# A change to a kernel

A Trainium2 kernel in Tile for eight cores. Each change is traced through the code before it is run; then its result is given, and at the end why.

## The inputs

From the reference program:

~~~python
D_MODEL = 1024
BATCH = 1
SEQ = 512
DEPTH = 1
MIX_WIDTH = D_MODEL
SGU_WIDTH = MIX_WIDTH // 2
SGU_HEADS = 4
SGU_HEAD_DIM = SGU_WIDTH // SGU_HEADS
SGU_CHUNK = 128
RET_WIDTH = MIX_WIDTH - SGU_WIDTH
RET_HEADS = 4
RET_HEAD_DIM = RET_WIDTH // RET_HEADS
RET_CHUNK = 128
ROPE_BASE = 10000.0
IN_WIDTH = 2 * SGU_WIDTH + 4 * RET_WIDTH
IN_SPLITS = (SGU_WIDTH, 2 * SGU_WIDTH, 2 * SGU_WIDTH + RET_WIDTH,
             2 * SGU_WIDTH + 2 * RET_WIDTH, 2 * SGU_WIDTH + 3 * RET_WIDTH)
PEER_HEADS = 8
PEER_N_KEYS = 128
PEER_N_EXPERTS = PEER_N_KEYS * PEER_N_KEYS
PEER_TOPK = 16
PEER_QUERY_DIM = 256
PEER_KEY_DIM = PEER_QUERY_DIM // 2
PEER_TOKEN_BLOCK = 128
LN_EPS = 1e-5
GN_EPS = 1e-5
DEEPNORM_ALPHA = (2.0 * DEPTH) ** 0.25
DEEPNORM_BETA = (8.0 * DEPTH) ** -0.25
kernel_name = "hybrid_sgu_retention_peer_deepnorm"
_drawn_inputs = setup_float32
def setup_float32(seed: int = 0) -> dict:
    key = jax.random.key(0)
    ks = jax.random.split(key, 20)
    f32 = jnp.float32
    nrm = lambda k, shape, scale: jax.random.normal(k, shape, f32) * scale
    base_decay = jnp.asarray(np.log(2.0 ** (5.0 + np.arange(RET_HEADS)) - 1.0), f32)
    return {
        "x": jax.random.normal(ks[0], (BATCH, SEQ, D_MODEL), f32),
        "w_in": nrm(ks[1], (DEPTH, D_MODEL, IN_WIDTH), D_MODEL ** -0.5),
        "sgu_ln_w": 1.0 + nrm(ks[2], (DEPTH, SGU_WIDTH), 0.02),
        "sgu_ln_b": nrm(ks[3], (DEPTH, SGU_WIDTH), 0.02),
        "sgu_w_s": nrm(ks[4], (DEPTH, SGU_HEADS, SGU_CHUNK, SGU_CHUNK), SGU_CHUNK ** -0.5),
        "sgu_b": 1.0 + nrm(ks[5], (DEPTH, SGU_HEADS, SGU_CHUNK), 0.02),
        "ret_decay_fwd": base_decay[None] + nrm(ks[6], (DEPTH, RET_HEADS), 0.05),
        "ret_decay_bwd": base_decay[None] + nrm(ks[7], (DEPTH, RET_HEADS), 0.05),
        "ret_gn_w": 1.0 + nrm(ks[8], (DEPTH, RET_WIDTH), 0.02),
        "w_out": nrm(ks[9], (DEPTH, MIX_WIDTH, D_MODEL), DEEPNORM_BETA * MIX_WIDTH ** -0.5),
        "ln1_w": 1.0 + nrm(ks[10], (DEPTH, D_MODEL), 0.02),
        "ln1_b": nrm(ks[11], (DEPTH, D_MODEL), 0.02),
        "peer_w_q": nrm(ks[12], (DEPTH, D_MODEL, PEER_HEADS * PEER_QUERY_DIM), D_MODEL ** -0.5),
        "peer_sub_keys": nrm(ks[13], (DEPTH, PEER_HEADS, 2, PEER_N_KEYS, PEER_KEY_DIM), PEER_KEY_DIM ** -0.5),
        "peer_u": nrm(ks[14], (DEPTH, PEER_N_EXPERTS, D_MODEL), D_MODEL ** -0.5),
        "peer_v": nrm(ks[15], (DEPTH, PEER_N_EXPERTS, D_MODEL), DEEPNORM_BETA),
        "ln2_w": 1.0 + nrm(ks[16], (DEPTH, D_MODEL), 0.02),
        "ln2_b": nrm(ks[17], (DEPTH, D_MODEL), 0.02),
    }
def setup_float32(seed=0):
    import zlib
    import numpy as np
    out = dict(_drawn_inputs(seed))
    spreads = {}
    factors = {'sgu_ln_w': 3.209,
     'sgu_ln_b': 3.275,
     'sgu_b': 3.139,
     'ret_gn_w': 3.358,
     'ln2_w': 2.855,
     'ln2_b': 2.874}
    for name, (base, spread) in spreads.items():
        noise = np.random.default_rng([zlib.crc32(name.encode()), seed]).standard_normal(out[name].shape)
        drawn = base * np.exp(spread * noise) if base else spread * noise
        out[name] = __import__('jax').numpy.asarray(drawn.astype(out[name].dtype))
    for name, factor in factors.items():
        out[name] = (out[name] * factor).astype(out[name].dtype)
    return out
def setup_inputs():
    return {k: jnp.asarray(v).astype(jnp.bfloat16) for k, v in setup_float32(0).items()}
~~~

## The kernel

This version passes the check below.

~~~python
import math
import numpy as np
import ml_dtypes
from concourse import mybir
import concourse.bass as bass
BF = mybir.dt.bfloat16
FP = mybir.dt.float16
F32 = mybir.dt.float32
I32 = mybir.dt.int32
U16 = mybir.dt.uint16
Alu = mybir.AluOpType
Act = mybir.ActivationFunctionType
AX = mybir.AxisListType
ALPHA = 2.0 ** 0.25
EPS = 1e-5
NWARM = 10
GROUP = [list(range(8))]
RECTS = ((0, 1, 16), (1, 1, 8), (2, 2, 5), (4, 4, 3), (8, 8, 1))
NCAND = sum(n * b for _, n, b in RECTS)
def input_shard_spec():
    all8 = ("core_a", "core_b", "hbm")
    head = ("core_a", "core_b")
    return {
        "sgu_w_s": (None, head, None, None),
        "sgu_b": (None, head, None),
        "sgu_ln_w": (None, head),
        "sgu_ln_b": (None, head),
        "ret_decay_fwd": (None, head),
        "ret_decay_bwd": (None, head),
        "ret_gn_w": (None, head),
        "peer_w_q": (None, None, all8),
        "peer_sub_keys": (None, all8, None, None, None),
        "peer_u": (None, all8, None),
        "peer_v": (None, all8, None),
    }
def _common_table():
    eye = np.eye(128, dtype=np.float32)
    p = np.arange(128)
    fold = 0.5 * ((p[:, None] % 64) == (p[None, :] % 64)).astype(np.float32)
    m = np.arange(32)
    sel = ((p[:, None] % 16) == (m[None, :] % 16)).astype(np.float32)
    hsel = np.zeros((128, 4, 2, 32), np.float32)
    for i in range(4):
        for h in range(2):
            hsel[:, i, h, :] = p[:, None] == (64 * h + 16 * i + m % 16)[None, :]
    fold4 = 0.25 * ((p[:, None] % 32) == (p[None, :] % 32)).astype(np.float32)
    iota2 = np.tile(np.arange(128, dtype=np.int32)[None, :], (128, 2))
    parts = [
        eye.astype(ml_dtypes.bfloat16).view(np.uint16),
        eye.astype(np.float16).view(np.uint16),
        sel.astype(ml_dtypes.bfloat16).view(np.uint16),
        hsel.reshape(128, 256).astype(np.float16).view(np.uint16),
        np.ascontiguousarray(fold).view(np.uint16),
        np.ascontiguousarray(fold4).view(np.uint16),
        np.ascontiguousarray(iota2).view(np.uint16),
    ]
    return np.ascontiguousarray(np.concatenate(parts, 1))
def _parity_table():
    rows = []
    p = np.arange(128)[:, None]
    c = np.arange(384)[None, :]
    inv = 10000.0 ** (-np.arange(64, dtype=np.float32) / 64.0)
    for par in range(2):
        own = np.arange(256) + 256 * par
        oth = np.arange(256) + 256 * (1 - par)
        pos = np.concatenate([own, oth]).astype(np.float32)
        ang = inv[:, None].astype(np.float32) * pos[None, :]
        cos = np.concatenate([np.cos(ang), np.cos(ang)], 0)
        sin = np.concatenate([-np.sin(ang), np.sin(ang)], 0)
        d_own = (c - p - 128).astype(np.float32)
        d_oth = d_own + 256 * (2 * par - 1)
        mask = np.where((np.arange(8) & 1) == par, 0.25, 0.0)[None, :].repeat(128, 0)
        rows.append(np.concatenate([cos, sin, d_own, d_oth, mask], 1).astype(np.float16))
    return np.ascontiguousarray(np.stack(rows).view(np.uint16))
def kernel(tc, ins, outs):
    nc = tc.nc
    out = outs[0]
    x, w_in, w_out = ins["x"], ins["w_in"], ins["w_out"]
    V, S, G, T = nc.vector, nc.scalar, nc.gpsimd, nc.tensor
    ct_dram = nc.inline_tensor(_common_table(), "common_tab")
    pt_dram = nc.inline_tensor(_parity_table(), "parity_tab")
    from contextlib import ExitStack
    with ExitStack() as es:
        es.enter_context(tc.manual_schedule(engines={mybir.EngineType.PE, mybir.EngineType.Activation, mybir.EngineType.DVE, mybir.EngineType.Pool, mybir.EngineType.SP}))
        sb = es.enter_context(tc.sbuf_pool(name="sb", bufs=1))
        sh = es.enter_context(tc.sbuf_pool(name="sh", bufs=4))
        uvp = es.enter_context(tc.sbuf_pool(name="uvp", bufs=8))
        wk = es.enter_context(tc.sbuf_pool(name="wk", bufs=2))
        pmm = es.enter_context(tc.psum_pool(name="pmm", bufs=5))
        ptp = es.enter_context(tc.psum_pool(name="ptp", bufs=2))
        pac = es.enter_context(tc.psum_pool(name="pac", bufs=1))
        def ps(shape, dt=F32, name="mm"):
            return pmm.tile(shape, dt, tag="mm", name=name)
        stR = sb.tile([128, 8, 4], F32, name="stR")
        adst = sb.tile([128, 8, 32], FP, name="adst")
        rdst = sb.tile([128, 8, 32], FP, name="rdst")
        hTc = [sb.tile([128, 8, 256], FP, name=f"hT{c}") for c in range(2)]
        seld = sb.tile([16, 8, 192], FP, name="seld")
        gd = [sb.tile([128, 8, 256], FP, name=f"gd{i}") for i in range(4)]
        rcv = [sb.tile([128, 1024], BF, name=f"rcv{i}") for i in range(4)]
        cc = es.enter_context(tc.collective(
            replica_groups=GROUP, sems=22,
            shared_outs=[t[:] for t in [stR, adst, rdst, *hTc, seld, *gd, *rcv]]))
        sem_i = [0]
        def send(dst, src, **kw):
            s = cc.sems[sem_i[0]]
            sem_i[0] += 1
            inc = cc.remote_dma_broadcast_einops(dst, src, remote_sem=s, **kw)
            cc.wait_inc(s, inc, acquire=[dst])
        pid = nc.sync.partition_id()
        par = pid % 2
        hcol = (pid >> 1).with_bounds(min_val=0, max_val=3) * 128
        ct = sb.tile([128, 1568], U16, name="ct")
        idb = ct[:, 0:128].bitcast(BF)
        idh = ct[:, 128:256].bitcast(FP)
        sel32 = ct[:, 256:288].bitcast(BF)
        hsel = ct[:, 288:544].bitcast(FP).rearrange("p (i h m) -> p i h m", i=4, h=2)
        fold = ct[:, 544:800].bitcast(F32)
        fold4 = ct[:, 800:1056].bitcast(F32)
        ci = ct[:, 1056:1568].bitcast(I32)
        iotx = sb.tile([128, 128, 8], FP, name="iotx")
        x2 = x[0].rearrange("(h a p) d -> h p a d", h=2, p=128)
        nc.scalar.dma_start(out=ct[:], in_=ct_dram[:, :])
        xn = [sh.tile([128, 2, 1024], BF, tag="zx", name=f"xn{h}") for h in range(2)]
        nc.sync.dma_start(out=xn[0][:], in_=x2[bass.ds(par, 1)][0])
        nc.sync.dma_start(out=xn[1][:], in_=x2[bass.ds(1 - par, 1)][0])
        W = [sh.tile([128, 768], BF, tag="uw", bufs=16, name=f"W{d}") for d in range(8)]
        pt = sb.tile([128, 1800], FP, name="pt")
        dec = sb.tile([128, 2], BF, name="dec")
        nc.scalar.dma_start(out=dec[:, 0:1], in_=ins["ret_decay_fwd"][:, :].to_broadcast([128, 1]))
        nc.scalar.dma_start(out=dec[:, 1:2], in_=ins["ret_decay_bwd"][:, :].to_broadcast([128, 1]))
        for d in range(8):
            nc.sync.dma_start(
                out=W[d][:].rearrange("p (s c) -> p s c", s=6),
                in_=w_in[0, d * 128:(d + 1) * 128, :].rearrange("p (s c) -> p s c", s=6)[:, :, bass.ds(hcol, 128)])
            if d == 3:
                nc.sync.dma_start(out=pt[:], in_=pt_dram[bass.ds(par, 1)][0].bitcast(FP))
        cosT, sinT = pt[:, 0:512], pt[:, 512:1024]
        mask8 = pt[:, 1792:1800]
        wsn = sb.tile([128, 128], BF, name="wsn")
        vecs = sb.tile([128, 3, 128], BF, name="vecs")
        bs = sb.tile([128, 1], BF, name="bs")
        skn = sb.tile([128, 2, 128], BF, name="skn")
        for k, n in enumerate(("sgu_ln_w", "sgu_ln_b", "ret_gn_w")):
            nc.sync.dma_start(out=vecs[:, k, :], in_=ins[n][:, :].to_broadcast([128, 128]))
        nc.sync.dma_start(out=wsn[:], in_=ins["sgu_w_s"][0, 0])
        nc.sync.dma_start(out=bs[:], in_=ins["sgu_b"][0].rearrange("h l -> l h"))
        wo = [sh.tile([128, 2, 1024], BF, tag="wg", name=f"wo{c}") for c in range(4)]
        un = [uvp.tile([128, 2, 1024], BF, tag="uv", name=f"u{c}") for c in range(8)]
        def load_wo(c):
            nc.sync.dma_start(out=wo[c][:], in_=w_out[0, c * 256:(c + 1) * 256, :].rearrange("(k p) n -> p k n", p=128))
        uv = ins["peer_u"][0].rearrange("(e p) d -> p e d", p=128)
        vv = ins["peer_v"][0].rearrange("(e p) d -> p e d", p=128)
        def load_u(c):
            nc.sync.dma_start(out=un[c][:], in_=uv[:, c * 2:(c + 1) * 2, :])
        xo = sb.tile([128, 512], BF, name="xo")
        xa = sb.tile([128, 512], FP, name="xa")
        ln1 = sb.tile([128, 2, 512], BF, name="ln1")
        ln2 = sb.tile([128, 2, 256], BF, name="ln2")
        wq = sb.tile([128, 8, 256], BF, name="wq")
        x_r = x[0].rearrange("(p r j) d -> r p j d", p=2, r=8)
        def gate(dst, src):
            V.tensor_copy(dst, src)
        load_wo(0)
        wz = sb.tile([128, 512], BF, name="wz")
        V.memset(wz[:], 0.0)
        lnsc = sb.tile([128, 1], F32, name="lnsc")
        V.memset(lnsc[:], math.log(128.0 ** -0.5))
        mhalf = sb.tile([128, 2], F32, name="mhalf")
        V.memset(mhalf[:], -0.5)
        ceps = sb.tile([128, 2], F32, name="ceps")
        V.memset(ceps[:, 0:1], 0.0)
        V.memset(ceps[:, 1:2], EPS)
        wp = pac.tile([128, 512], F32, name="wp", tag="acc")
        def warm(n):
            for _ in range(n):
                T.matmul(wp[:], wz[:, 0:128], wz[:], start=True, stop=True)
        warm(NWARM)
        G.iota(iotx[:], [[1, 128], [0, 8]], base=0, channel_multiplier=0, allow_small_or_imprecise_dtypes=True)
        S.preload_act_table_set("natural_log_exp_and_others")
        xTt = [sh.tile([128, 4, 512], BF, tag="zx", name=f"xT{g}") for g in range(2)]
        def xTd(d, lo, n):
            return xTt[d // 4][:, d % 4, lo:lo + n]
        for a in range(4):
            for g in range(2):
                p_ = ptp.tile([128, 4, 128], BF, tag="tp", name="xtp")
                for k in range(4):
                    T.transpose(p_[:, k, :], xn[a // 2][:, a % 2, (g * 4 + k) * 128:(g * 4 + k + 1) * 128], idb)
                (V.tensor_copy if g else S.copy)(xTt[g][:, :, a * 128:(a + 1) * 128], p_[:])
            warm(2)
        dx = sb.tile([128, 2], F32, name="dx")
        V.tensor_copy(dx[:], dec[:])
        dneg = sb.tile([128, 2], F32, name="dneg")
        V.scalar_tensor_tensor(dneg[:], dx[:], -1.0, dx[:], Alu.mult, Alu.min)
        de = sb.tile([128, 2], F32, name="de")
        S.activation(de[:], dneg[:], Act.Exp)
        dl = sb.tile([128, 2], F32, name="dl")
        S.activation(dl[:], de[:], Act.Ln, bias=1.0)
        lg = sb.tile([128, 2], F32, name="lg")
        V.scalar_tensor_tensor(lg[:], dx[:], 0.0, dl[:], Alu.min, Alu.subtract)
        nlb = sb.tile([128, 1], F32, name="nlb")
        V.tensor_scalar(nlb[:], lg[:, 1:2], -1.0, None, Alu.mult)
        ex = wk.tile([128, 768], F32, name="ex", tag="sx", bufs=1)
        V.tensor_scalar(ex[:], pt[:, 1024:1792], nlb[:], None, Alu.mult)
        V.scalar_tensor_tensor(ex[:], pt[:, 1024:1792], lg[:, 0:1], ex[:], Alu.mult, Alu.min)
        Dm = sb.tile([128, 2, 384], FP, name="Dm")
        S.activation(Dm[:].rearrange("p a c -> p (a c)"), ex[:], Act.Exp, bias=lnsc[:])
        S.preload_act_table_set("gelu_and_others")
        gnw = sb.tile([128, 128], FP, name="gnw")
        rs = sb.tile([128, 2], F32, name="rs")
        t2 = sb.tile([128, 128], FP, name="t2")
        wsT = sb.tile([128, 128], BF, name="wsT")
        skT = sb.tile([128, 256], BF, name="skT")
        def w_view(d, sl):
            return W[d][:].rearrange("p (a b) -> p a b", a=3)[:, sl, :]
        nat = [ps([128, 512], name=f"nat{t}") for t in range(2)]
        kT_ps = ps([128, 512], name="kT")
        qT_ps = ps([128, 256], name="qT")
        vo_ps = ps([128, 2, 128], name="vo")
        for d in range(8):
            fl = dict(start=d == 0, stop=d == 7)
            for t in range(2):
                T.matmul(nat[t][:], xTd(d, t * 128, 128), w_view(d, slice(0, 3, 2)), **fl)
            T.matmul(kT_ps[:], W[d][:, 384:512], xTd(d, 0, 512), **fl)
            T.matmul(qT_ps[:], W[d][:, 256:384], xTd(d, 0, 256), **fl)
        for t in range(2):
            for d in range(8):
                T.matmul(vo_ps[:, t, :], xTd(d, (2 + t) * 128, 128), W[d][:, 512:640], start=d == 0, stop=d == 7)
        p_ = ptp.tile([128, 128], BF, tag="tp", name="wstp")
        T.transpose(p_[:], wsn[:], idb)
        guv = sb.tile([128, 2, 256], FP, name="guv")
        rv = sb.tile([128, 4, 128], FP, name="rv")
        th = sb.tile([128, 2, 128], FP, name="th")
        rgc = sb.tile([128, 2, 128], FP, name="rgc")
        sg = sb.tile([128, 2, 128], FP, name="sg")
        kr = sb.tile([128, 512], FP, name="kr")
        qr = sb.tile([128, 256], FP, name="qr")
        ksw = sb.tile([128, 512], FP, name="ksw")
        qsw = sb.tile([128, 256], FP, name="qsw")
        mv = sb.tile([128, 2, 2], F32, name="mv")
        st = sb.tile([128, 2, 2], F32, name="st")
        b6s = [wk.tile([128, 6], F32, name="b6") for t in range(2)]
        for t in range(2):
            S.activation(guv[:, t, :], nat[t][:, 0:256], Act.Gelu)
            V.bn_stats(b6s[t][:], guv[:, t, 128:256])
        S.copy(ksw[0:64, :], kT_ps[64:128, :])
        S.copy(ksw[64:128, :], kT_ps[0:64, :])
        S.copy(qsw[0:64, :], qT_ps[64:128, :])
        S.copy(qsw[64:128, :], qT_ps[0:64, :])
        for t in range(2):
            S.copy(rv[:, t, :], nat[t][:, 256:384])
        S.copy(rv[:, 2:4, :], vo_ps[:])
        S.copy(wsT[:], p_[:])
        for t in range(2):
            S.activation(th[:, t, :], nat[t][:, 384:512], Act.Tanh, scale=0.5)
            S.copy(rgc[:, t, :], nat[t][:, 384:512])
        for t in range(2):
            V.bn_aggr(mv[:, t, :], b6s[t][:])
        V.tensor_tensor(st[:, :, 1], mv[:, :, 0], mv[:, :, 0], Alu.mult)
        V.tensor_copy(st[:, :, 0], mv[:, :, 0])
        V.scalar_tensor_tensor(st[:, :, 1], st[:, :, 1], EPS, mv[:, :, 1], Alu.add, Alu.add)
        send(stR[:], st[:].rearrange("p a b -> p (a b)"), repeat="R p f -> S p R f")
        warm(4)
        for src, dst, sw, n in ((kT_ps, kr, ksw, 512), (qT_ps, qr, qsw, 256)):
            V.tensor_tensor(dst[:], src[:], cosT[:, 0:n], Alu.mult)
            V.tensor_tensor(sw[:], sw[:], sinT[:, 0:n], Alu.mult)
            V.tensor_tensor(dst[:], dst[:], sw[:], Alu.add)
        s_ps = []
        for m in range(4):
            p_ = ps([128, 256], name="rs_ps")
            T.matmul(p_[:], kr[:, m * 128:(m + 1) * 128], qr[:], start=True, stop=True)
            s_ps.append(p_)
        warm(4)
        for c in (1, 2, 3):
            gate(wo[c][0:1, 0, 0:1], stR[0:1, 0, 0:1])
            load_wo(c)
        for h in range(2):
            nc.sync.dma_start(out=xo[h * 64:(h + 1) * 64, :], in_=x_r[bass.ds(pid, 1)][0, :, :, h * 512:(h + 1) * 512])
        for k, n in enumerate(("ln1_w", "ln1_b")):
            for h in range(2):
                nc.sync.dma_start(out=ln1[h * 64:(h + 1) * 64, k, :], in_=ins[n][:, h * 512:(h + 1) * 512].to_broadcast([64, 512]))
        nc.sync.dma_start(out=skn[:], in_=ins["peer_sub_keys"][0, 0].rearrange("t n k -> n t k"))
        load_u(0)
        stm = sb.tile([128, 8, 4], F32, name="stm")
        V.tensor_tensor(stm[:], stR[:], mask8.unsqueeze(2).to_broadcast([128, 8, 4]), Alu.mult)
        sts = sb.tile([128, 2, 2], F32, name="sts")
        V.tensor_reduce(sts[:].rearrange("p a b -> p (a b)"), stm[:].rearrange("p r f -> p f r"), AX.X, Alu.add)
        svar = sb.tile([128, 2], F32, name="svar")
        V.tensor_tensor(svar[:], sts[:, :, 0], sts[:, :, 0], Alu.mult)
        V.tensor_tensor(svar[:], sts[:, :, 1], svar[:], Alu.subtract)
        def rstd(name, var, n):
            r = sb.tile([128, n], F32, name=name)
            G.tensor_tensor(r[:], var, mhalf[:, 0:n], Alu.pow)
            return r
        gw = sb.tile([128, 2, 128], FP, name="gw")
        gc = sb.tile([128, 2, 128], FP, name="gc")
        bc2 = lambda ap: ap.unsqueeze(1).to_broadcast([128, 2, 128])
        G.tensor_tensor(gw[:], guv[:, :, 0:128], bc2(vecs[:, 0, :]), Alu.mult)
        srs = rstd("srs", svar[:], 2)
        V.tensor_scalar(gnw[:], vecs[:, 2, :], 0.5, None, Alu.mult)
        sd = sb.tile([128, 4, 256], FP, name="sd")
        for m in range(4):
            lo = 128 - 128 * (m % 2)
            V.tensor_tensor(sd[:, m, :], s_ps[m][:], Dm[:, m // 2, lo:lo + 256], Alu.mult)
        xh = sb.tile([128, 2, 128], FP, name="xh")
        for t in range(2):
            V.tensor_scalar(xh[:, t, :], guv[:, t, 128:256], sts[:, t, 0:1], srs[:, t:t + 1], Alu.subtract, Alu.mult)
        V.tensor_reduce(rs[:, 0:1], wsn[:], AX.X, Alu.add)
        V.tensor_copy(rs[:, 1:2], bs[:])
        V.tensor_scalar(t2[:], vecs[:, 1, :], rs[:, 0:1], rs[:, 1:2], Alu.mult, Alu.add)
        G.tensor_tensor(sg[:], th[:], rgc[:], Alu.mult)
        G.tensor_tensor(sg[:], sg[:], rgc[:], Alu.add)
        G.tensor_tensor(sg[:], sg[:], bc2(gnw[:]), Alu.mult)
        G.tensor_tensor(gc[:], guv[:, :, 0:128], bc2(t2[:]), Alu.mult)
        o_ps = ps([128, 2, 128], name="o_ps")
        for t in range(2):
            for m in range(4):
                T.matmul(o_ps[:, t, :], sd[:, m, t * 128:(t + 1) * 128], rv[:, m, :], start=m == 0, stop=m == 3)
        pm = ps([128, 256], name="pm")
        T.matmul(pm[:], wsT[:], xh[:].rearrange("p t c -> p (t c)"), start=True, stop=True)
        warm(6)
        mvr = sb.tile([128, 2, 2], F32, name="mvr")
        b6s = [wk.tile([128, 6], F32, name="b6r") for t in range(2)]
        for t in range(2):
            V.bn_stats(b6s[t][:], o_ps[:, t, :])
        for t in range(2):
            V.bn_aggr(mvr[:, t, :], b6s[t][:])
        rv2 = sb.tile([128, 2], F32, name="rv2")
        V.tensor_scalar(rv2[:], mvr[:, :, 1], EPS, None, Alu.add)
        rr = rstd("rr", rv2[:], 2)
        on = sb.tile([128, 2, 128], FP, name="on")
        for t in range(2):
            V.scalar_tensor_tensor(on[:, t, :], o_ps[:, t, :], mvr[:, t, 0:1], sg[:, t, :], Alu.subtract, Alu.mult)
        a_ = sb.tile([128, 2, 128], FP, name="a_")
        V.tensor_tensor(a_[:], pm[:].rearrange("p (t c) -> p t c", t=2), gw[:], Alu.mult)
        V.tensor_tensor(a_[:], a_[:], gc[:], Alu.add)
        for t in range(2):
            V.tensor_scalar(on[:, t, :], on[:, t, :], rr[:, t:t + 1], None, Alu.mult)
        aT = sb.tile([128, 256], FP, name="aT")
        q_ = ptp.tile([128, 2, 128], FP, tag="tp", name="atp")
        for t in range(2):
            T.transpose(q_[:, t, :], a_[:, t, :], idh)
        S.copy(aT[:], q_[:].rearrange("p a b -> p (a b)"))
        send(adst[:], aT[:].rearrange("p (s f) -> p s f", s=8), rearrange="R p S f -> S p R f")
        rT = sb.tile([128, 256], FP, name="rT")
        q_ = ptp.tile([128, 2, 128], FP, tag="tp", name="rtp")
        for t in range(2):
            T.transpose(q_[:, t, :], on[:, t, :], idh)
        V.tensor_copy(rT[:], q_[:].rearrange("p a b -> p (a b)"))
        send(rdst[:], rT[:].rearrange("p (s f) -> p s f", s=8), rearrange="R p S f -> S p R f")
        V.tensor_scalar(xa[:], xo[:], ALPHA, None, Alu.mult)
        uT = [None] * 16
        def u_transposes(e):
            uT[e] = sh.tile([128, 8, 128], BF, tag="uw", bufs=16, name=f"uT{e}")
            for g in range(2):
                p_ = ptp.tile([128, 4, 128], BF, tag="tp", name="utp")
                for k in range(4):
                    dd = g * 4 + k
                    T.transpose(p_[:, k, :], un[e // 2][:, e % 2, dd * 128:(dd + 1) * 128], idb)
                S.copy(uT[e][:, g * 4:(g + 1) * 4, :], p_[:])
        p_ = ptp.tile([128, 2, 128], BF, tag="tp", name="sktp")
        for k in range(2):
            T.transpose(p_[:, k, :], skn[:, k, :], idb)
        S.copy(skT[:], p_[:].rearrange("p a b -> p (a b)"))
        gate(wq[0:1, 0, 0:1], rdst[0:1, 0, 0:1])
        nc.sync.dma_start(out=wq[:], in_=ins["peer_w_q"][0].rearrange("(k p) n -> p k n", p=128))
        for c in (1, 2):
            load_u(c)
        pmix = pac.tile([128, 512], F32, name="pmix", tag="acc")
        for h in range(2):
            T.matmul(pmix[h * 64:(h + 1) * 64, :], idh[:, h * 64:(h + 1) * 64], xa[:], start=True, stop=False)
        for k in range(8):
            src = adst if k < 4 else rdst
            hh = (k % 4) * 2
            for h in range(2):
                T.matmul(pmix[h * 64:(h + 1) * 64, :], src[:, hh:hh + 2, :], wo[k // 2][:, k % 2, h * 512:(h + 1) * 512], start=False, stop=k == 7)
        u_transposes(0)
        u_transposes(1)
        def ln_stats(y):
            b6 = wk.tile([128, 6], F32, name="lb6")
            ss = wk.tile([128, 2], F32, name="lss")
            V.bn_stats(b6[:], y)
            V.bn_aggr(ss[:], b6[:])
            V.scalar_tensor_tensor(ss[:, 1:2], ss[:, 0:1], ss[:, 0:1], ss[:, 1:2], Alu.mult, Alu.add)
            return ss
        def ln_center(nm, y, ss, fmat, w, n):
            pf_ = ps([128, 2], name="lnf")
            T.matmul(pf_[:], fmat, ss[:], start=True, stop=True)
            s2 = wk.tile([128, 2], F32, name="ls2")
            V.tensor_tensor(s2[:], pf_[:], ceps[:], Alu.add)
            var = wk.tile([128, 1], F32, name="lvar")
            V.scalar_tensor_tensor(var[:], s2[:, 0:1], s2[:, 0:1], s2[:, 1:2], Alu.mult, Alu.subtract, reverse1=True)
            r = rstd(nm + "r", var[:], 1)
            tt = wk.tile([128, n], F32, name="ltt", tag="ltt", bufs=1)
            V.scalar_tensor_tensor(tt[:], y, s2[:, 0:1], w, Alu.subtract, Alu.mult)
            return tt, r
        hn = sb.tile([128, 512], FP, name="hn")
        ha = sb.tile([128, 512], FP, name="ha")
        ss1 = ln_stats(pmix[:])
        tt1, r1 = ln_center("l1", pmix[:], ss1, fold, ln1[:, 0, :], 512)
        u_transposes(2)
        hTo = sb.tile([128, 2, 2, 2, 64], FP, name="hTo")
        for c in range(2):
            cs = slice(c * 256, (c + 1) * 256)
            V.scalar_tensor_tensor(hn[:, cs], tt1[:, cs], r1[:], ln1[:, 1, cs], Alu.mult, Alu.add)
            p_ = ptp.tile([128, 2, 128], FP, tag="tp", name="htp")
            for k in range(2):
                T.transpose(p_[:, k, :], hn[:, (c * 2 + k) * 128:(c * 2 + k + 1) * 128], idh)
            S.copy(hTo[:, c].rearrange("p b h t -> p (b h t)"), p_[:].rearrange("p b n -> p (b n)"))
            send(hTc[c][:], hTo[:, c].rearrange("p b h t -> p (b h t)"), repeat="R p f -> S p R f")
        V.tensor_scalar(ha[:], hn[:], ALPHA, None, Alu.mult)
        for e in (3, 4, 5):
            u_transposes(e)
        def hTd(d):
            k, h = d % 4, d // 4
            return hTc[k // 2][:, :, ((k % 2) * 2 + h) * 64:((k % 2) * 2 + h + 1) * 64]
        DORD = (0, 4, 1, 5, 2, 6, 3, 7)
        gate(un[3][0:1, 0, 0:1], hTc[1][0:1, 0, 0:1])
        for c in range(3, 8):
            load_u(c)
        for k, n in enumerate(("ln2_w", "ln2_b")):
            for f in range(4):
                nc.sync.dma_start(out=ln2[f * 32:(f + 1) * 32, k, :], in_=ins[n][:, f * 256:(f + 1) * 256].to_broadcast([32, 256]))
        qh = sb.tile([128, 2, 4, 8, 16], FP, name="qh")
        q_ps = [ps([128, 512], name="q_ps") for p in range(2)]
        for c in range(2):
            for p in range(2):
                for d in DORD[c * 4:c * 4 + 4]:
                    T.matmul(q_ps[p][:], wq[:, d, p * 128:(p + 1) * 128], hTd(d), start=d == 0, stop=d == 7)
        for i in (0, 2):
            for p in range(2):
                (V.tensor_copy if p else S.copy)(qh[:, p, i:i + 2], q_ps[p][:].rearrange("p (r i j) -> p i r j", r=8, i=4)[:, i:i + 2])
        qv = qh[:].rearrange("p c i r j -> p c i (r j)")
        VV = sb.tile([128, 4, 2, 2, 16], F32, name="VV")
        for i in range(4):
            p_ = ps([128, 256], name="s_ps")
            for p in range(2):
                T.matmul(p_[:, p * 128:(p + 1) * 128], qv[:, p, i], skT[:, p * 128:(p + 1) * 128], start=True, stop=True)
            sc = wk.tile([128, 256], I32, name="sc")
            V.scalar_tensor_tensor(sc[:], p_[:].bitcast(I32), -128, ci, Alu.bitwise_and, Alu.bitwise_or)
            for p in range(2):
                s_ = sc[:, p * 128:(p + 1) * 128].bitcast(F32)
                V.max(VV[:, i, 0, p, 0:8], s_)
                s2_ = wk.tile([128, 128], F32, name="srep")
                V.match_replace(s2_[:], VV[:, i, 0, p, 0:8], s_, -3e38)
                V.max(VV[:, i, 0, p, 8:16], s2_[:])
        ixi = sb.tile([128, 4, 2, 16], I32, name="ixi")
        V.tensor_scalar(ixi[:], VV[:, :, 0].bitcast(I32), 127, None, Alu.bitwise_and)
        V.tensor_scalar(VV[:, :, 1, 0, :], ixi[:, :, 0, :], 128.0, 4096.0, Alu.mult, Alu.add)
        V.tensor_copy(VV[:, :, 1, 1, :], ixi[:, :, 1, :])
        cand = sb.tile([128, 8, NCAND], F32, name="cand")
        v8 = VV[:].rearrange("p i k q n -> p (i k) q n")
        off = 0
        for a0, na, nb in RECTS:
            V.tensor_tensor(
                cand[:, :, off:off + na * nb].rearrange("p k (a b) -> p k a b", a=na),
                v8[:, :, 0, a0:a0 + na].unsqueeze(3).to_broadcast([128, 8, na, nb]),
                v8[:, :, 1, 0:nb].unsqueeze(2).to_broadcast([128, 8, na, nb]), Alu.add)
            off += na * nb
        c4 = cand[:].rearrange("p (i k) c -> p i k c", k=2)
        top = sb.tile([128, 4, 16], F32, name="top")
        rep = sb.tile([128, 4, NCAND], F32, name="rep")
        for i in range(4):
            V.max(top[:, i, 0:8], c4[:, i, 0, :])
        cm = sb.tile([128, 4, NCAND], F32, name="cm")
        V.tensor_tensor(cm[:], c4[:, :, 0, :], top[:, :, 0:1].to_broadcast([128, 4, NCAND]), Alu.subtract)
        for i in range(4):
            V.match_replace(rep[:, i, :], top[:, i, 0:8], c4[:, i, 0, :], -3e38)
            V.max(top[:, i, 8:16], rep[:, i, :])
            V.match_replace(rep[:, i, :], top[:, i, 8:16], rep[:, i, :], -3e38)
        Q = sb.tile([128, 4, NCAND], F32, name="Q")
        Qh = Q[:].bitcast(FP).rearrange("p i (c t) -> p i c t", t=2)
        Qu = Q[:].bitcast(U16).rearrange("p i (c t) -> p i c t", t=2)
        V.scalar_tensor_tensor(Qu[:, :, :, 1], rep[:], -2e38, c4[:, :, 1, :], Alu.is_lt, Alu.mult)
        sel = sb.tile([128, 4, 16], F32, name="sel")
        rep2 = sb.tile([128, 4, NCAND], F32, name="rep2")
        sdt = sb.tile([128, 4, 3, 16], FP, name="sdt")
        def select():
            S.activation(Qh[:, :, :, 0], cm[:], Act.Exp)
            for i in range(4):
                V.max(sel[:, i, 0:8], Q[:, i, :])
                V.match_replace(rep2[:, i, :], sel[:, i, 0:8], Q[:, i, :], 0.0)
                V.max(sel[:, i, 8:16], rep2[:, i, :])
            selh = sel[:].bitcast(FP).rearrange("p i (c t) -> p i c t", t=2)[:, :, :, 0]
            selu = sel[:].bitcast(U16).rearrange("p i (c t) -> p i c t", t=2)[:, :, :, 1]
            Z = sb.tile([128, 4], F32, name="Z")
            V.tensor_reduce(Z[:], selh, AX.X, Alu.add)
            rz = sb.tile([128, 4], F32, name="rz")
            V.reciprocal(rz[:], Z[:])
            ii = sb.tile([128, 2, 4, 16], U16, name="ii")
            V.tensor_scalar(ii[:, 0], selu, 7, None, Alu.logical_shift_right)
            V.tensor_scalar(ii[:, 1], selu, 127, None, Alu.bitwise_and)
            V.tensor_scalar(sdt[:, :, 0, :], ii[:, 0], 32, None, Alu.subtract)
            V.tensor_copy(sdt[:, :, 1, :], ii[:, 1])
            V.tensor_tensor(sdt[:, :, 2, :], selh, rz[:].unsqueeze(2).to_broadcast([128, 4, 16]), Alu.mult)
            send(seld[:], sdt[:].rearrange("p i k n -> p (i k n)"), rearrange="R (S j) f -> S j R f")
        Zt = [sh.tile([128, 16, 8, 16], FP, tag="zx", name=f"Z{i}") for i in range(4)]
        def mm1(e):
            p_ = ps([128, 8, 4, 16], name="e_ps")
            for d in DORD:
                T.matmul(p_[:].rearrange("p r i j -> p (r i j)"), uT[e][:, d, :], hTd(d), start=d == 0, stop=d == 7)
            for i in range(4):
                S.activation(Zt[i][:, e], p_[:, :, i, :], Act.Gelu)
        selT = sb.tile([128, 3, 64], FP, name="selT")
        sv = sb.tile([16, 12, 8, 16], FP, name="sv")
        def sel_transposes():
            V.tensor_copy(sv[:], seld[:].rearrange("j h (a n) -> j a h n", n=16))
            p_ = ptp.tile([128, 3, 64], FP, tag="tp", name="setp")
            for i in range(4):
                for k in range(3):
                    T.transpose(p_[:, k, i * 16:(i + 1) * 16], sv[:, i * 3 + k].rearrange("j h n -> j (h n)"), idh[0:16, 0:16])
            V.tensor_copy(selT[:], p_[:])
        def gates(i):
            g_ = sh.tile([128, 8, 16, 16], FP, tag="wg", name=f"gs{i}")
            for b in range(2):
                A = wk.tile([128, 128, 8], FP, name="Aoh")
                B = wk.tile([128, 128, 8], FP, name="Boh")
                bt = lambda k: selT[:, k, i * 16 + b * 8:i * 16 + b * 8 + 8].unsqueeze(1).to_broadcast([128, 128, 8])
                V.tensor_tensor(B[:], iotx[:], bt(1), Alu.is_equal)
                V.tensor_tensor(A[:], iotx[:], bt(0), Alu.is_equal)
                V.tensor_tensor(A[:], A[:], bt(2), Alu.mult)
                for q in range(2):
                    p_ = ps([128, 4, 128], name="g_ps")
                    for c in range(4):
                        T.matmul(p_[:, c, :], B[:, :, q * 4 + c], A[:, :, q * 4 + c], start=True, stop=True)
                    j0 = b * 8 + q * 4
                    S.copy(g_[:].rearrange("p s e j -> p (s e) j")[:, :, j0:j0 + 4].rearrange("p n j -> p j n"), p_[:])
            send(gd[i][:], g_[:].rearrange("p s e j -> p s (e j)"), rearrange="R p S f -> S p R f")
        vn = []
        for e in range(16):
            if 6 <= e + 3 < 16:
                u_transposes(e + 3)
            mm1(e)
            if e % 2:
                t = uvp.tile([128, 2, 1024], BF, tag="uv", name=f"v{e // 2}")
                nc.sync.dma_start(out=t[:], in_=vv[:, e - 1:e + 1, :])
                vn.append(t)
            if e == 3:
                select()
            if e == 6:
                sel_transposes()
            if e in (7, 9, 11, 13):
                gates((e - 7) // 2)
        for i, c in ((0, 0), (1, 0), (2, 0), (0, 1), (1, 1), (2, 1), (3, 0), (3, 1)):
            if True:
                zs = slice(c * 8, (c + 1) * 8)
                V.tensor_tensor(Zt[i][:, zs], Zt[i][:, zs], gd[i][:].rearrange("p r (e j) -> p e r j", e=16)[:, zs], Alu.mult)
        o_r = out[0].rearrange("(p r k j) d -> p k j r d", p=2, r=8, k=2)
        tails = {}
        def mm2(i, h, last):
            ob = wk.tile([128, 512], BF, name="ob")
            p_ = ps([128, 512], name="o_ps")
            for e in range(16):
                T.matmul(p_[:], Zt[i][:, e].rearrange("p r j -> p (r j)"), vn[e // 2][:, e % 2, h * 512:(h + 1) * 512], start=e == 0, stop=e == 15)
            if last:
                V.tensor_copy(ob[:, 0:224], p_[:, 0:224])
                S.copy(ob[:, 224:512], p_[:, 224:512])
            else:
                S.copy(ob[:], p_[:])
            send(rcv[i][:, h * 512:(h + 1) * 512], ob[:], rearrange="R (S j) f -> S (R j) f")
        def tail_sum(i):
            pf = pac.tile([128, 256], F32, name="pf", tag="acc")
            for f in range(4):
                T.matmul(pf[f * 32:(f + 1) * 32, :], hsel[:, i, f // 2, :], ha[:, (f % 2) * 256:(f % 2 + 1) * 256], start=True, stop=False)
            for f in range(4):
                T.matmul(pf[f * 32:(f + 1) * 32, :], sel32, rcv[i][:, f * 256:(f + 1) * 256], start=False, stop=True)
            tails[i] = (pf, ln_stats(pf[:]))
        def tail_out(i):
            pf, ss = tails[i]
            tt, r = ln_center(f"l2{i}", pf[:], ss, fold4, ln2[:, 0, :], 256)
            ob2 = wk.tile([128, 256], BF, name="ob2")
            V.scalar_tensor_tensor(ob2[:], tt[:], r[:], ln2[:, 1, :], Alu.mult, Alu.add)
            fin = gd[i][:].bitcast(BF)
            send(fin, ob2[:], repeat="R p f -> S p R f")
            for f in range(4):
                eng = nc.scalar if (f % 2 and i == 3) else nc.sync
                eng.dma_start(out=o_r[i // 2, i % 2][:, :, f * 256:(f + 1) * 256], in_=fin[f * 32:f * 32 + 16])
        for i in range(4):
            for h in range(2):
                mm2(i, h, i == 3 and h == 1)
                if i and h == 0:
                    tail_sum(i - 1)
                if i and h == 1:
                    tail_out(i - 1)
        tail_sum(3)
        tail_out(3)
~~~

## The check

Each version is built for the chip and then run in the instruction-level simulator with its race detector on. The run must end, and the outputs must be finite and agree with the reference within bounds. A version can fail by a data race, a semaphore race, a deadlock, NaN or inf, wrong values, a read of memory that it has not written, or a refusal by the build. The simulator fills memory that was never written with NaN and refuses most reads of bytes that still belong to an earlier tile. Tile gives a tile its slot at its first write; tiles of one tag take their slots in the order in which the code first writes them, while other ready work may be reordered; a deadlock over slots is found when the kernel is built.

## Change 1, to the kernel above

~~~diff
--- before.py
+++ after.py
@@ -138,13 +138,10 @@
         cosT, sinT = pt[:, 0:512], pt[:, 512:1024]
         mask8 = pt[:, 1792:1800]
         wsn = sb.tile([128, 128], BF, name="wsn")
-        vecs = sb.tile([128, 3, 128], BF, name="vecs")
-        bs = sb.tile([128, 1], BF, name="bs")
+        vecs = sb.tile([128, 2, 128], BF, name="vecs")
+        bs = sb.tile([1, 128], BF, name="bs")
+        gnb = sb.tile([128, 1], BF, name="gnb")
         skn = sb.tile([128, 2, 128], BF, name="skn")
-        for k, n in enumerate(("sgu_ln_w", "sgu_ln_b", "ret_gn_w")):
-            nc.sync.dma_start(out=vecs[:, k, :], in_=ins[n][:, :].to_broadcast([128, 128]))
-        nc.sync.dma_start(out=wsn[:], in_=ins["sgu_w_s"][0, 0])
-        nc.sync.dma_start(out=bs[:], in_=ins["sgu_b"][0].rearrange("h l -> l h"))
         wo = [sh.tile([128, 2, 1024], BF, tag="wg", name=f"wo{c}") for c in range(4)]
         un = [uvp.tile([128, 2, 1024], BF, tag="uv", name=f"u{c}") for c in range(8)]
         def load_wo(c):
@@ -160,8 +157,13 @@
         wq = sb.tile([128, 8, 256], BF, name="wq")
         x_r = x[0].rearrange("(p r j) d -> r p j d", p=2, r=8)
         def gate(dst, src):
-            V.tensor_copy(dst, src)
+            G.tensor_copy(dst, src)
         load_wo(0)
+        nc.sync.dma_start(out=wsn[:], in_=ins["sgu_w_s"][0, 0])
+        for k, n in enumerate(("sgu_ln_w", "sgu_ln_b")):
+            nc.sync.dma_start(out=vecs[:, k, :], in_=ins[n][:, :].to_broadcast([128, 128]))
+        nc.sync.dma_start(out=bs[:], in_=ins["sgu_b"][0])
+        nc.sync.dma_start(out=gnb[:], in_=ins["ret_gn_w"][:, :].rearrange("a c -> c a"))
         wz = sb.tile([128, 512], BF, name="wz")
         V.memset(wz[:], 0.0)
         lnsc = sb.tile([128, 1], F32, name="lnsc")
@@ -203,12 +205,13 @@
         ex = wk.tile([128, 768], F32, name="ex", tag="sx", bufs=1)
         V.tensor_scalar(ex[:], pt[:, 1024:1792], nlb[:], None, Alu.mult)
         V.scalar_tensor_tensor(ex[:], pt[:, 1024:1792], lg[:, 0:1], ex[:], Alu.mult, Alu.min)
-        Dm = sb.tile([128, 2, 384], FP, name="Dm")
-        S.activation(Dm[:].rearrange("p a c -> p (a c)"), ex[:], Act.Exp, bias=lnsc[:])
+        Dm = sb.tile([128, 4, 256], FP, name="Dm")
+        for m in range(2):
+            S.activation(Dm[:, m:4:2, :], ex[:].rearrange("p (a c) -> p a c", a=2)[:, :, 128 - 128 * m:384 - 128 * m], Act.Exp, bias=lnsc[:])
         S.preload_act_table_set("gelu_and_others")
-        gnw = sb.tile([128, 128], FP, name="gnw")
-        rs = sb.tile([128, 2], F32, name="rs")
-        t2 = sb.tile([128, 128], FP, name="t2")
+        gnw = sb.tile([128, 1], F32, name="gnw")
+        ones = sb.tile([1, 128], BF, name="ones")
+        V.memset(ones[:], 1.0)
         wsT = sb.tile([128, 128], BF, name="wsT")
         skT = sb.tile([128, 256], BF, name="skT")
         def w_view(d, sl):
@@ -229,6 +232,8 @@
         p_ = ptp.tile([128, 128], BF, tag="tp", name="wstp")
         T.transpose(p_[:], wsn[:], idb)
         guv = sb.tile([128, 2, 256], FP, name="guv")
+        guT = sb.tile([128, 256], FP, name="guT")
+        p2_ = ptp.tile([128, 2, 128], FP, tag="tp", name="gutp")
         rv = sb.tile([128, 4, 128], FP, name="rv")
         th = sb.tile([128, 2, 128], FP, name="th")
         rgc = sb.tile([128, 2, 128], FP, name="rgc")
@@ -243,6 +248,8 @@
         for t in range(2):
             S.activation(guv[:, t, :], nat[t][:, 0:256], Act.Gelu)
             V.bn_stats(b6s[t][:], guv[:, t, 128:256])
+        for t in range(2):
+            T.transpose(p2_[:, t, :], guv[:, t, 0:128], idh)
         S.copy(ksw[0:64, :], kT_ps[64:128, :])
         S.copy(ksw[64:128, :], kT_ps[0:64, :])
         S.copy(qsw[0:64, :], qT_ps[64:128, :])
@@ -251,6 +258,7 @@
             S.copy(rv[:, t, :], nat[t][:, 256:384])
         S.copy(rv[:, 2:4, :], vo_ps[:])
         S.copy(wsT[:], p_[:])
+        S.copy(guT[:], p2_[:].rearrange("p a b -> p (a b)"))
         for t in range(2):
             S.activation(th[:, t, :], nat[t][:, 384:512], Act.Tanh, scale=0.5)
             S.copy(rgc[:, t, :], nat[t][:, 384:512])
@@ -260,19 +268,18 @@
         V.tensor_copy(st[:, :, 0], mv[:, :, 0])
         V.scalar_tensor_tensor(st[:, :, 1], st[:, :, 1], EPS, mv[:, :, 1], Alu.add, Alu.add)
         send(stR[:], st[:].rearrange("p a b -> p (a b)"), repeat="R p f -> S p R f")
+        V.tensor_scalar(gnw[:], gnb[:], 0.5, None, Alu.mult)
         warm(4)
         for src, dst, sw, n in ((kT_ps, kr, ksw, 512), (qT_ps, qr, qsw, 256)):
             V.tensor_tensor(dst[:], src[:], cosT[:, 0:n], Alu.mult)
             V.tensor_tensor(sw[:], sw[:], sinT[:, 0:n], Alu.mult)
             V.tensor_tensor(dst[:], dst[:], sw[:], Alu.add)
-        s_ps = []
+        s_ps = [ps([128, 2, 256], name="rs_ps") for _ in range(2)]
         for m in range(4):
-            p_ = ps([128, 256], name="rs_ps")
-            T.matmul(p_[:], kr[:, m * 128:(m + 1) * 128], qr[:], start=True, stop=True)
-            s_ps.append(p_)
+            T.matmul(s_ps[m // 2][:, m % 2, :], kr[:, m * 128:(m + 1) * 128], qr[:], start=True, stop=True)
         warm(4)
+        gate(wo[1][0:1, 0, 0:1], stR[0:1, 0, 0:1])
         for c in (1, 2, 3):
-            gate(wo[c][0:1, 0, 0:1], stR[0:1, 0, 0:1])
             load_wo(c)
         for h in range(2):
             nc.sync.dma_start(out=xo[h * 64:(h + 1) * 64, :], in_=x_r[bass.ds(pid, 1)][0, :, :, h * 512:(h + 1) * 512])
@@ -280,7 +287,6 @@
             for h in range(2):
                 nc.sync.dma_start(out=ln1[h * 64:(h + 1) * 64, k, :], in_=ins[n][:, h * 512:(h + 1) * 512].to_broadcast([64, 512]))
         nc.sync.dma_start(out=skn[:], in_=ins["peer_sub_keys"][0, 0].rearrange("t n k -> n t k"))
-        load_u(0)
         stm = sb.tile([128, 8, 4], F32, name="stm")
         V.tensor_tensor(stm[:], stR[:], mask8.unsqueeze(2).to_broadcast([128, 8, 4]), Alu.mult)
         sts = sb.tile([128, 2, 2], F32, name="sts")
@@ -292,32 +298,26 @@
             r = sb.tile([128, n], F32, name=name)
             G.tensor_tensor(r[:], var, mhalf[:, 0:n], Alu.pow)
             return r
-        gw = sb.tile([128, 2, 128], FP, name="gw")
-        gc = sb.tile([128, 2, 128], FP, name="gc")
-        bc2 = lambda ap: ap.unsqueeze(1).to_broadcast([128, 2, 128])
-        G.tensor_tensor(gw[:], guv[:, :, 0:128], bc2(vecs[:, 0, :]), Alu.mult)
         srs = rstd("srs", svar[:], 2)
-        V.tensor_scalar(gnw[:], vecs[:, 2, :], 0.5, None, Alu.mult)
-        sd = sb.tile([128, 4, 256], FP, name="sd")
-        for m in range(4):
-            lo = 128 - 128 * (m % 2)
-            V.tensor_tensor(sd[:, m, :], s_ps[m][:], Dm[:, m // 2, lo:lo + 256], Alu.mult)
-        xh = sb.tile([128, 2, 128], FP, name="xh")
-        for t in range(2):
-            V.tensor_scalar(xh[:, t, :], guv[:, t, 128:256], sts[:, t, 0:1], srs[:, t:t + 1], Alu.subtract, Alu.mult)
-        V.tensor_reduce(rs[:, 0:1], wsn[:], AX.X, Alu.add)
-        V.tensor_copy(rs[:, 1:2], bs[:])
-        V.tensor_scalar(t2[:], vecs[:, 1, :], rs[:, 0:1], rs[:, 1:2], Alu.mult, Alu.add)
         G.tensor_tensor(sg[:], th[:], rgc[:], Alu.mult)
         G.tensor_tensor(sg[:], sg[:], rgc[:], Alu.add)
-        G.tensor_tensor(sg[:], sg[:], bc2(gnw[:]), Alu.mult)
-        G.tensor_tensor(gc[:], guv[:, :, 0:128], bc2(t2[:]), Alu.mult)
+        vm = sb.tile([128, 2, 128], FP, name="vm")
+        for t in range(2):
+            V.scalar_tensor_tensor(vm[:, t, :], guv[:, t, 128:256], sts[:, t, 0:1], vecs[:, 0, :], Alu.subtract, Alu.mult)
+        sd = sb.tile([128, 4, 256], FP, name="sd")
+        for m in range(2):
+            V.tensor_tensor(sd[:, 2 * m:2 * m + 2, :], s_ps[m][:], Dm[:, 2 * m:2 * m + 2, :], Alu.mult)
+        xh = sb.tile([128, 2, 128], FP, name="xh")
+        for t in range(2):
+            V.scalar_tensor_tensor(xh[:, t, :], vm[:, t, :], srs[:, t:t + 1], vecs[:, 1, :], Alu.mult, Alu.add)
         o_ps = ps([128, 2, 128], name="o_ps")
         for t in range(2):
             for m in range(4):
                 T.matmul(o_ps[:, t, :], sd[:, m, t * 128:(t + 1) * 128], rv[:, m, :], start=m == 0, stop=m == 3)
-        pm = ps([128, 256], name="pm")
-        T.matmul(pm[:], wsT[:], xh[:].rearrange("p t c -> p (t c)"), start=True, stop=True)
+        pm = ps([128, 2, 128], name="pm")
+        for t in range(2):
+            T.matmul(pm[:, t, :], xh[:, t, :], wsT[:], start=True, stop=False)
+            T.matmul(pm[:, t, :], ones[:], bs[:], start=False, stop=True)
         warm(6)
         mvr = sb.tile([128, 2, 2], F32, name="mvr")
         b6s = [wk.tile([128, 6], F32, name="b6r") for t in range(2)]
@@ -328,25 +328,20 @@
         rv2 = sb.tile([128, 2], F32, name="rv2")
         V.tensor_scalar(rv2[:], mvr[:, :, 1], EPS, None, Alu.add)
         rr = rstd("rr", rv2[:], 2)
+        aT = sb.tile([128, 256], FP, name="aT")
+        V.tensor_tensor(aT[:], pm[:].rearrange("p t l -> p (t l)"), guT[:], Alu.mult)
+        send(adst[:], aT[:].rearrange("p (s f) -> p s f", s=8), rearrange="R p S f -> S p R f")
         on = sb.tile([128, 2, 128], FP, name="on")
         for t in range(2):
             V.scalar_tensor_tensor(on[:, t, :], o_ps[:, t, :], mvr[:, t, 0:1], sg[:, t, :], Alu.subtract, Alu.mult)
-        a_ = sb.tile([128, 2, 128], FP, name="a_")
-        V.tensor_tensor(a_[:], pm[:].rearrange("p (t c) -> p t c", t=2), gw[:], Alu.mult)
-        V.tensor_tensor(a_[:], a_[:], gc[:], Alu.add)
         for t in range(2):
             V.tensor_scalar(on[:, t, :], on[:, t, :], rr[:, t:t + 1], None, Alu.mult)
-        aT = sb.tile([128, 256], FP, name="aT")
-        q_ = ptp.tile([128, 2, 128], FP, tag="tp", name="atp")
-        for t in range(2):
-            T.transpose(q_[:, t, :], a_[:, t, :], idh)
-        S.copy(aT[:], q_[:].rearrange("p a b -> p (a b)"))
-        send(adst[:], aT[:].rearrange("p (s f) -> p s f", s=8), rearrange="R p S f -> S p R f")
         rT = sb.tile([128, 256], FP, name="rT")
         q_ = ptp.tile([128, 2, 128], FP, tag="tp", name="rtp")
         for t in range(2):
             T.transpose(q_[:, t, :], on[:, t, :], idh)
-        V.tensor_copy(rT[:], q_[:].rearrange("p a b -> p (a b)"))
+        warm(6)
+        V.tensor_scalar(rT[:], q_[:].rearrange("p a b -> p (a b)"), gnw[:], None, Alu.mult)
         send(rdst[:], rT[:].rearrange("p (s f) -> p s f", s=8), rearrange="R p S f -> S p R f")
         V.tensor_scalar(xa[:], xo[:], ALPHA, None, Alu.mult)
         uT = [None] * 16
@@ -364,16 +359,17 @@
         S.copy(skT[:], p_[:].rearrange("p a b -> p (a b)"))
         gate(wq[0:1, 0, 0:1], rdst[0:1, 0, 0:1])
         nc.sync.dma_start(out=wq[:], in_=ins["peer_w_q"][0].rearrange("(k p) n -> p k n", p=128))
-        for c in (1, 2):
+        for c in (0, 1, 2):
             load_u(c)
         pmix = pac.tile([128, 512], F32, name="pmix", tag="acc")
-        for h in range(2):
-            T.matmul(pmix[h * 64:(h + 1) * 64, :], idh[:, h * 64:(h + 1) * 64], xa[:], start=True, stop=False)
-        for k in range(8):
-            src = adst if k < 4 else rdst
-            hh = (k % 4) * 2
+        for k in (0, 1, 2, 3, None, 4, 5, 6, 7):
             for h in range(2):
-                T.matmul(pmix[h * 64:(h + 1) * 64, :], src[:, hh:hh + 2, :], wo[k // 2][:, k % 2, h * 512:(h + 1) * 512], start=False, stop=k == 7)
+                if k is None:
+                    T.matmul(pmix[h * 64:(h + 1) * 64, :], idh[:, h * 64:(h + 1) * 64], xa[:], start=False, stop=False)
+                    continue
+                src = adst if k < 4 else rdst
+                hh = (k % 4) * 2
+                T.matmul(pmix[h * 64:(h + 1) * 64, :], src[:, hh:hh + 2, :], wo[k // 2][:, k % 2, h * 512:(h + 1) * 512], start=k == 0, stop=k == 7)
         u_transposes(0)
         u_transposes(1)
         def ln_stats(y):
@@ -398,7 +394,6 @@
         ha = sb.tile([128, 512], FP, name="ha")
         ss1 = ln_stats(pmix[:])
         tt1, r1 = ln_center("l1", pmix[:], ss1, fold, ln1[:, 0, :], 512)
-        u_transposes(2)
         hTo = sb.tile([128, 2, 2, 2, 64], FP, name="hTo")
         for c in range(2):
             cs = slice(c * 256, (c + 1) * 256)
@@ -409,7 +404,7 @@
             S.copy(hTo[:, c].rearrange("p b h t -> p (b h t)"), p_[:].rearrange("p b n -> p (b n)"))
             send(hTc[c][:], hTo[:, c].rearrange("p b h t -> p (b h t)"), repeat="R p f -> S p R f")
         V.tensor_scalar(ha[:], hn[:], ALPHA, None, Alu.mult)
-        for e in (3, 4, 5):
+        for e in (2, 3, 4):
             u_transposes(e)
         def hTd(d):
             k, h = d % 4, d // 4
@@ -528,7 +523,7 @@
             send(gd[i][:], g_[:].rearrange("p s e j -> p s (e j)"), rearrange="R p S f -> S p R f")
         vn = []
         for e in range(16):
-            if 6 <= e + 3 < 16:
+            if 5 <= e + 3 < 16:
                 u_transposes(e + 3)
             mm1(e)
             if e % 2:
~~~

### Trace

1. The hunks, in order.
 - `vecs` shrinks to 2 rows, `bs` becomes [1,128], `gnb` [128,1] is new, and the small SP loads move.
 - `gate` moves from V to G. The loads of `wsn`, `vecs`, `bs` and `gnb` now follow `load_wo(0)`.
 - `Dm` becomes [128,4,256], filled by two ACT instructions. `gnw` is [128,1] F32, and `ones` [1,128] is new.
 - `guT` and a `tp` tile `p2_` are new, with two PE transposes and one ACT copy.
 - `gnw` is computed after the stR send. `s_ps` is two full-bank tiles. There is one gate before `wo` 1 to 3, and `load_u(0)` moves.
 - SGU arithmetic: `gw`, `gc`, `t2`, `rs` go; `vm` is new; `pm` is transposed with a K=1 bias matmul.
 - `aT` is formed directly and `a_` goes. `rT` is scaled by `gnw`, and `warm(6)` is added.
 - `pmix` matmuls are reordered, and u transposes are rescheduled (2,3,4, then from 5).

2. Who writes the new small buffers? `bs` comes from `ins["sgu_b"][0]`: the head-sharded (1,1,128) indexed by 0 gives (1,128), matching [1,128]. `gnb` takes the (1,128) shard as "c a", giving [128,1]. `ones` is written by `V.memset`. `vecs[:, 0]` is ln weight and `vecs[:, 1]` is ln bias; no read of index 2 remains, since `gnw` now reads `gnb`. Every first read follows its writer in program order, so Tile tracks each pair.

3. Do removed names survive in a read? `rs`, `t2`, `gw`, `gc`, `a_` and `bc2` were read only inside removed lines. `p_` in `S.copy(wsT[:], p_[:])` still names the `wstp` tile, because the new tile is bound to `p2_`. This closes.

4. Dm. The old product used `Dm[:, m // 2, lo:lo + 256]` with lo = 128 for even m and 0 for odd. The new m=0 pass writes indices 0 and 2 from columns 128:384 of both halves; m=1 writes 1 and 3 from 0:256. So index 0 = (a0,128), 1 = (a0,0), 2 = (a1,128), 3 = (a1,0), the old mapping. Input and output are both [128,2,256]. `ex` has no other writer between the two reads.

5. `s_ps[m // 2][:, m % 2, :]`: [128,2,256] F32 is 2048 bytes, one bank. Does the second `start=True` destroy the first half? The Trainium skill's PSUM page says `first_mm` clears bits and not data over the bank, and each half is a complete one-matmul group. Columns 0:256 stay intact. `sd[:, 2m:2m+2]` then multiplies halves 2m and 2m+1 by the matching Dm indices.

6. `mm` slots, 5. nat0, nat1, kT, qT, vo hold all five. rs_ps0 and rs_ps1 need two releases, o_ps and pm two more. The nat tiles end with the `rgc` copies, kT and qT with the `kr`/`qr` products, vo with the `rv` copy. Could ACT be stuck before those? It passes `S.copy(guT...)`, which waits for the PE transposes of `guv`; those wait only for the earlier Gelu activations on ACT, and on PE they stand before the rs_ps matmuls. No cycle. V's kr/qr work waits only on ACT's `ksw`/`qsw` copies, issued earlier.

7. `tp` slots, 2. `wstp` and `gutp` are live together after all xtp tiles are copied. `rtp` next needs the `wsT` copy, early on ACT. Later utp and htp tiles are each copied by ACT in the order in which PE writes them. fp16 transpose into an fp16 tile with `idh` matches dtypes; each run is 128 even, so pairs are aligned.

8. SGU algebra. Old: pm[l,c]·u·w + u·(b_ln·rowsum(ws) + bs). New xh[m,c] = (v−mean)·w·srs + b_ln; `pm[:, t, :]` is [c,l] = Σ_m xh[m,c]·wsT[m,l] + 1·bs[l]. Σ_m b_ln·ws[l,m] equals b_ln·rowsum, so the sums agree. `guT[c, t*128+l]` is u transposed, so `aT` has the old [c,(t l)] layout. Shapes: lhsT `ones` [1,128], rhs `bs` [1,128], both at partition 0, giving [128,128].

9. Bits in `pm`, 1024 bytes in one bank. t=0: start sets, the bias matmul accumulates. Then t=1's start clears bits across the bank. Is anything of t=0 still to add? No: its group ended with `stop=True` before t=1 begins, since the loop nests both matmuls per t.

10. gnw. `sg` no longer carries it; channel scaling is applied in `rT` with channel on the partition after the transpose, where `gnw` is [128,1] F32 = 0.5·weight. Per-partition scaling commutes with `rr`, which is per token. One PSUM tensor input on V and an SBUF fp16 output are legal.

11. `gate` on Pool. Operands are `wo`, `stR`, `wq`, `rdst`, `un[3]`, `hTc[1]`, all SBUF, so the no-PSUM rule is met. Could Pool blocking on stR hang? In program order `send(stR...)` precedes it, and the next G operation, the `srs` pow, needs stR anyway. The wq gate follows the rdst send; the next G arithmetic is `l1r`, which needs pmix and so rdst. The un[3] gate follows both hTc sends. No send that a gate needs stands behind it.

12. Ungated `wo[2]`, `wo[3]`: first written by DMA with four `wg` slots for four tiles. The gate's write to `wo[1]` and its DMA overlap, so Tile orders them. The later gs tiles reuse these slots after pmix's reads.

13. pmix. k=0 starts h=0 (partitions 0–63) and h=1 (64–127): different quadrants, so neither clears the other. Then k=1,2,3, xa, 4 to 7, all `start=False` onto bits set at k=0; `stop` at 7. All 512 columns are covered by k=0. The added `warm(6)` writes `wp`, the previous `acc` tile, before pmix's first write, so the slot order stands.

14. u schedule. Before the loop: 0,1 and 2,3,4. In the loop e=2 gives 5, e=3 gives 6, e=12 gives 15. mm1(2) uses uT2, mm1(5) uses uT5 from e=2. `v0` at e=1 reuses u0, transposed already; `v2` at e=5 reuses u2, whose chunk 5 went at e=2; `v7` at e=15 follows chunk 15. `uv` first writes stay in order 0,1,2, gate 3, 4 to 7. `uw`: uT8 onward takes W slots, long free.

15. Semaphores: stR, adst, rdst, 2 hTc, seld, 4 gd, 8 rcv, 4 fin = 22, equal to `sems=22`. The number and sequence of sends are unchanged.

16. Weighing. No fault survives. The riskiest new access is the K=1 bias accumulation into `pm`, closed by `start=False` directly after its own group's start and before the next group's clear. The Pool gates come next, closed by the sends preceding them. The forecast is that this version passes; the remaining doubt lies in builder rules the printed lines do not show.

Verdict before the run: it passes the check (chance of passing: 88 in 100).

### Result

The version passed the check.

## Why change 1 passed

A near version read memory that it had not written, or went out of bounds:

~~~text
concourse.bass_interp.WorkerFailure: Worker process crashed during simulation: 1 (exit code 1), 2 (exit code 1), 3 (exit code 1), 4 (exit code 1), 5 (exit code 1), 6 (exit code 1), 7 (exit code 1), 8 (exit code 1)
Worker 1 raised RuntimeError: Attempt to read data for psum tensor gutp_353 (id: 16) accessed memory that's potentially conflicting with
- xtp_264 (line 188, id: 9)
(The other workers' errors are in this exception's `raised`, and on stderr.)
~~~

From that version to this one:

~~~diff
--- before.py
+++ after.py
@@ -249,4 +249,6 @@
             S.activation(guv[:, t, :], nat[t][:, 0:256], Act.Gelu)
             V.bn_stats(b6s[t][:], guv[:, t, 128:256])
+        for t in range(2):
+            T.transpose(p2_[:, t, :], guv[:, t, 0:128], idh)
         S.copy(ksw[0:64, :], kT_ps[64:128, :])
         S.copy(ksw[64:128, :], kT_ps[0:64, :])
@@ -261,6 +263,4 @@
             S.activation(th[:, t, :], nat[t][:, 384:512], Act.Tanh, scale=0.5)
             S.copy(rgc[:, t, :], nat[t][:, 384:512])
-        for t in range(2):
-            T.transpose(p2_[:, t, :], guv[:, t, 0:128], idh)
         for t in range(2):
             V.bn_aggr(mv[:, t, :], b6s[t][:])
~~~

The risky new access is `S.copy(guT[:], p2_[:].rearrange("p a b -> p (a b)"))`, which reads the new `gutp` tile. It holds because `T.transpose(p2_[:, t, :], guv[:, t, 0:128], idh)` stands earlier in the code, directly after the Gelu loop. Tile therefore sees a write before the read, gives `p2_` its slot at that write, and makes ACT wait for PE.

In the near version those two transposes stood after the `th`/`rgc` loop, so after the copy. The copy then had no earlier writer to wait for. Its message says a read of `gutp_353` met memory "potentially conflicting with" `xtp_264`: the read reached bytes of an earlier tile of the `tp` tag, which has two buffers. The deciding rule, from the check's text and this message, is that a tile gets its slot at its first write and a read must follow it in the code.

The other new accesses also close. The bias matmul into `pm[:, t, :]` follows its own start and ends before t=1 clears the bank's bits. The `s_ps` halves are finished one-matmul groups, and the Skill's PSUM page says `first_mm` clears bits, not data.

On a chip. No chip run of this version is shown, and a pass in the simulator leaves that open.

The trace in hindsight. The forecast was right. Step 6 decided it: the `guT` copy waits for transposes of `guv` already issued, and beyond `idh` and PE's own earlier work they need only earlier ACT work and a free slot. Its "those wait only for the earlier Gelu activations on ACT" is false as worded: `gutp` also waits for a `tp` slot. Eight `xtp` tiles and `wstp` precede it on two buffers, so it is the tenth tile and likely takes the slot of the last `xtp`, copied by V. Step 7 has the missing part, so no cycle arises. Step 6's "V's kr/qr work waits only on ACT's `ksw`/`qsw` copies" is false too: the first product of each pair reads `kT_ps` or `qT_ps` from PE and `cosT` from the `pt` load, and in the code the `gnw` line, which waits for the `gnb` load, stands before it on V. All of these are issued earlier, so the conclusion stands. The recounts hold: 22 sends, five `mm` slots, 2048 bytes per `s_ps` tile, chunk 5 at e=2 and chunk 15 at e=12. The pass settles step 16's doubt about builder rules.

To carry over. When a change adds a PSUM tile filled by one engine and copied out by another, check that the filling lines stand before the copy in the code; Tile orders the read only behind writes it has already seen.
